# A change to a kernel

A Trainium2 kernel in raw Bass. Each change is traced through the code before it is run; then its result is given, and at the end why.

## The inputs

From the reference program:

~~~python
D_MODEL = 1024
BATCH = 1
SEQ = 1024
DEPTH = 1
DEC_BATCH = 8
DEC_SEQ = 4
PAST_LEN = 4096
PAGE_SIZE = 128
N_HEADS = 16
HEAD_DIM = D_MODEL // N_HEADS
N_KV_HEADS = 4
GQA_GROUP = N_HEADS // N_KV_HEADS
WINDOW = 128
ATTN_BLOCK = WINDOW
ROPE_THETA = 10000.0
NEG_INF = -1e30
LRU_WIDTH = D_MODEL
LRU_BLOCKS = 16
LRU_BLOCK_W = LRU_WIDTH // LRU_BLOCKS
CONV_WIDTH = 4
LRU_C = 8.0
N_GROUPS = 4
EXPERTS_PER_GROUP = 8
N_EXPERTS = N_GROUPS * EXPERTS_PER_GROUP
TOP_K = 2
D_EXPERT = D_MODEL // 2
MOE_BLOCK = 128
NORM_EPS = 1e-6
Q_DIM = N_HEADS * HEAD_DIM
KV_DIM = N_KV_HEADS * HEAD_DIM
IN_DIM = Q_DIM + 2 * KV_DIM + 2 * LRU_WIDTH + 2 * D_MODEL
kernel_name = 'hybrid_swa_rglru_hmoe_decode_step'
~~~

The reference program's inputs, by name, type and shape:

~~~text
x_prompt: float32 [1, 1024, 1024]
x_sample: float32 [8, 4, 1024]
cache_k_win: float32 [1, 8, 128, 4, 64]
cache_v_win: float32 [1, 8, 128, 4, 64]
state_conv: float32 [1, 8, 3, 1024]
state_h: float32 [1, 8, 1024]
c_prompt: float32 [1, 1024]
c_sample: float32 [8, 1024]
w_ada: float32 [1, 1024, 6144]
b_ada: float32 [1, 6144]
g_pre_mix: float32 [1, 1024]
g_post_mix: float32 [1, 1024]
g_pre_ffn: float32 [1, 1024]
g_post_ffn: float32 [1, 1024]
w_in: float32 [1, 1024, 5632]
sinks: float32 [1, 16]
w_conv: float32 [1, 4, 1024]
b_conv: float32 [1, 1024]
w_lru_a: float32 [1, 16, 64, 64]
b_lru_a: float32 [1, 1024]
w_lru_x: float32 [1, 16, 64, 64]
b_lru_x: float32 [1, 1024]
lru_lambda: float32 [1, 1024]
w_attn_branch: float32 [1, 1024, 1024]
w_lru_branch: float32 [1, 1024, 1024]
w_out: float32 [1, 1024, 1024]
w_router_group: float32 [1, 1024, 4]
b_router_group: float32 [1, 4]
w_router_expert: float32 [1, 1024, 32]
b_router_expert: float32 [1, 32]
w_exp_gate: float32 [1, 32, 1024, 512]
w_exp_up: float32 [1, 32, 1024, 512]
w_exp_down: float32 [1, 32, 512, 1024]
~~~

## The kernel

This version passes the check below. Parts that the changes do not touch are left out, as marked.

~~~python
from contextlib import ExitStack
from functools import lru_cache
import numpy as np
import concourse.bass as bass
from concourse import mybir
from concourse.alu_op_type import AluOpType as ALU
F32 = mybir.dt.float32
F32R = mybir.dt.float32r
BF16 = mybir.dt.bfloat16
I32 = mybir.dt.int32
U32 = mybir.dt.uint32
ACT = mybir.ActivationFunctionType
AX_X = mybir.AxisListType.X
P = 128
D = 1024
SEQ = 1024
NB, NT = 8, 4
NS = NB * NT
PAST = 4096
TOK = SEQ + NS
KC = D // P
HD = 64
KV = 256
GRP = 3
GW = TOK // GRP
BLKS = SEQ // P
TILES = BLKS + 1
SCALE = 0.125
EPS = 1e-6
NE, NG, EPG = 32, 4, 8
FE = 512
FC = FE // P
A_MAX = 2 * TOK
QS = 32
LANES = P // QS
CAPS = (5, 3, 4, 2, 2, 2, 3, 3, 2, 6, 2, 2, 3, 3, 3, 3, 2, 3, 3, 2, 6, 2, 2, 2, 2, 4, 2, 2, 4, 2, 2, 4)
SETS = 3
PLANE = 2048
SPARE = (2 * PLANE, 2 * PLANE + 32)
AM = 32
NSTEP = KC
N_QK = 30
N_PROJ = N_QK + 12 * KC
GELU_C = 0.7978845608028654
GELU_A = 0.044715
N_LATER = 4 * KC
N_SLAB = 2 * KC
SB = D // 2 // KC
LF = 4
BY_PE = [1, 2, 4, 5, 7]
BY_DVE = [0, 3, 6, 8]
N_SMALL, N_LATE = 7, 4
PIECES = KC // 2
RQ = TOK // 4
CUT = ((0, 384), (384, 768), (768, TOK))
CW = 384
RAW, UP = 5, 3
XPAD = 3
def worst_overflow():
    room = sorted((QS * q for q in CAPS), reverse=True)
    @lru_cache(None)
    def chunks(r, least, left):
        if r < 0:
            return 0
        found = [-A_MAX]
        for k in range(TOK // P + 1):
            count = max(least, room[r] + P * (k - 1) + 1 if k else 0)
            if count <= TOK and count * (r + 1) <= left:
                found.append(-(-max(0, count - room[r]) // P) + chunks(r - 1, count, left - count))
        return max(found)
    return chunks(NE - 1, 0, A_MAX)
TAIL = NE - 1
SIZED = sorted(range(NE), key=lambda n: -CAPS[n])
PLACE_RANK = {n: r for r, n in enumerate(SIZED)}
QUARTERS = [n for n in range(TAIL) for _ in range(CAPS[n])]
ROUNDS = len(QUARTERS) // LANES
assert CAPS[TAIL] == LANES and len(QUARTERS) == ROUNDS * LANES
MAXOV = worst_overflow()
MAXB = ROUNDS + 1 + MAXOV
OVJ = (TOK + P - 1) // P
LATE = ROUNDS % 2
FIRST = {n: QUARTERS.index(n) // LANES for n in range(TAIL)}
LAST = {n: (len(QUARTERS) - 1 - QUARTERS[::-1].index(n)) // LANES for n in range(TAIL)}
def lanes(r):
    q = QUARTERS[LANES * r:LANES * r + LANES]
    for w in (4, 2, 1):
        groups = [q[l:l + w] for l in range(0, LANES, w)]
        if all(len(set(g)) == 1 for g in groups):
            return [(l * w * QS, w * QS, g[0]) for l, g in enumerate(groups)]
def expert_loads():
    when = {"gate": lambda n: (LAST[n] - 1, 1), "up": lambda n: (LAST[n], 0), "down": lambda n: (LAST[n], 2)}
    first = [(n, kind) for n in range(SETS) for kind in ("gate", "up", "down")]
    later = [(when[kind](n - SETS), n, kind) for n in range(SETS, TAIL) for kind in ("gate", "up", "down")]
    return first + [(n, kind) for _, n, kind in sorted(later, key=lambda t: t[:2])]
def weight_order():
    order = []
    for g in range(GRP):
        for o in range(KC):
            order += [("ga", g, o), ("gr", g, o)]
            order += [("out", g - 1, 2 * o)] if g and o < 4 else []
            order += [("at", g, o)]
            order += [("lr", g, o - 1)] if o else []
            order += [("out", g - 1, 2 * o + 1)] if g and o < 4 else []
        order += [("lr", g, KC - 1)]
    order += [("out", GRP - 1, q) for q in range(KC)]
    return order
STEPS = weight_order()
STEP = {key: n for n, key in enumerate(STEPS)}
PRODUCTS = [key for key in STEPS if key[0] != "out"]
SIGMOIDS = {key: n + 1 for n, key in enumerate(key for key in PRODUCTS if key[0] in ("ga", "gr"))}
SCALED = {key: n + 1 for n, key in enumerate(key for key in PRODUCTS if key[0] in ("at", "lr"))}
SOURCES = {"ga": 0, "gr": 0, "at": 1, "lr": 2}
def pair_order():
    order = [(0, 1), (1, 1), (2, 1), (0, 2)] + [((m + 1) % 2, (m + 1) // 2 + 1) for m in range(2, 10)] + [(1, 6), (0, 7), (0, 8)]
    for i in range(2, KC):
        order += [(1, 5 + i)] + ([(0, 7 + i)] if i + 1 < KC else [])
    return order + [(1, 5 + KC)]
PAIR = {key: n + 1 for n, key in enumerate(pair_order())}
class Chain:
    def __init__(self, eng, sem):
        self.eng, self.sem, self.base, self.n = eng, sem, 0, 0
    def __call__(self, ins):
        self.n += 1
        ins.then_inc(self.sem, 1)
        self.eng.wait_ge(self.sem, self.base + self.n)
    def enter(self, i, per):
        self.kept, self.per, self.start = self.n, per, self.base
        self.base, self.n = self.base + self.kept + i * per, 0
    def leave(self, trips):
        assert self.n == self.per, (self.n, self.per)
        self.base, self.n = self.start, self.kept + trips * self.per
def build(nc, I, O):
    ctx = ExitStack()
    with ctx:
        base0 = (nc.sbuf_base + 63) // 64 * 64
        room = (nc.sbuf_usable_end - base0) // 4
        def at(name, shape, word, dt=F32):
            words = int(np.prod(shape[1:])) * (2 if dt == BF16 else 4) // 4
            assert word + words <= room, (name, word, words, room)
            return nc.alloc_sbuf_tensor_at(name, list(shape), dt, offset=base0 + 4 * word)
# ... lines 141 to 145 left out
        def small(name, shape, dt=F32):
            nonlocal cur
            t = at(name, shape, cur, dt)
            cur += (int(np.prod(shape[1:])) * (2 if dt == BF16 else 4) + 31) // 32 * 8
            return t
# ... lines 151 to 175 left out
        EW = KC * FE * 2 + FC * D
# ... lines 177 to 267 left out
        def keep(name, shape, dt=F32):
            nonlocal rcur
            t = at(name, shape, rcur, dt)
            rcur += (int(np.prod(shape[1:])) * (2 if dt == BF16 else 4) + 31) // 32 * 8
            return t
# ... lines 273 to 313 left out
        TK = TILES * 2
# ... lines 315 to 359 left out
        ps = ctx.enter_context(nc.psum_tensor("ps", [P, 8, 512], F32))
        h2_dram = nc.dram_tensor("h2_dram", [TOK, D], F32)
        x1_dram = nc.dram_tensor("x1_dram", [TOK, D], F32)
        hp_dram = [nc.dram_tensor(n, [P, KC, TOK], F32) for n in ("hp_up_dram", "hp_low_dram")]
        o_dram = nc.dram_tensor("o_dram", [P, KC, TOK], F32)
        ol_dram = nc.dram_tensor("ol_dram", [P, KC, TOK], F32)
        mod_dram = nc.dram_tensor("mod_dram", [2, 4, AM, 512], F32)
        y_dram = nc.dram_tensor("y_dram", [SPARE[1] + 1, D], F32)
        def sem(name):
            return ctx.enter_context(nc.semaphore(name))
# ... lines 370 to 407 left out
        ld_g, ld_u, ld_d = [[sem(f"ld_{n}{s}") for s in range(SETS)] for n in "gud"]
        idx_ready, xg_ready, xg_used = sem("idx_ready"), [sem("xg_ready0"), sem("xg_ready1")], sem("xg_used")
        x_low_half, x_high_half = sem("x_low_half"), sem("x_high_half")
        gate_done, up_done, sg_ready, a_ready = sem("gate_done"), sem("up_done"), sem("sg_ready"), sem("a_ready")
        a_turned, a_kept = sem("a_turned"), sem("a_kept")
        y_half, y_done, y_kept = sem("y_half"), sem("y_done"), sem("y_kept")
        st_y, w_ready = [sem("st_y0"), sem("st_y1")], sem("w_ready")
        st_x1, ld_x1 = sem("st_x1"), sem("ld_xf")
        ch_moe, ch_fin2 = sem("ch_moe"), sem("ch_fin2")
# ... lines 417 to 421 left out
        def row_sum(t):
            n = P if t < BLKS else NS
            if t in BY_PE:
                return ps[0:n, 2 * BY_PE.index(t) % 8:2 * BY_PE.index(t) % 8 + 2, :].rearrange("p h n -> p (h n)")
            return fy[0:n, t, 0, :]
        def bc(ap, shape):
            return ap.broadcast_to(list(shape))
        def grp(t):
            return t.rearrange("p (g t) -> p g t", g=GRP)
        def ge(eng, s, v):
            if not (isinstance(v, int) and v <= 0):
                eng.wait_ge(s, v)
        def halves_at(s):
            return (((0, 0),), ((0, 1), (1, 0)), ((1, 1), (2, 0)), ((2, 1),), ((3, 0),), ((3, 1),), ((4, 0), (4, 1)), ((5, 0), (5, 1)),
                    ((6, 1), (7, 1), (8, 1)), ((9, 1), (10, 1), (11, 1)))[s]
        GC = [slice(g * GW, (g + 1) * GW) for g in range(GRP)]
        def width(g):
            return CUT[g][1] - CUT[g][0]
        def tiles(g):
            return [(3 * g + j, j, P if 3 * g + j < BLKS else NS) for j in range(3)]
        def bank(key):
            return (3, 0, 1, 2)[PRODUCTS.index(key) % 4]
        def first_bank(n):
            return (0, 1, 2, 3, 6, 7)[n]
        def mix_bank(g, hf, j):
            return j if g == GRP - 1 and hf else 4 + j
        def turning(g, o, q):
            r = 4 * (o - 5) + q
            return (r // 3, r % 3) if g and 0 <= r < 9 else (None, None)
        def slab_bank(s):
            return (s - 1) % 3 if s else 7
        def s_bank(q):
            return (3, 5, 6)[q]
        def number(i, o):
            return N_QK + 12 * i - 3 + o + (3 if isinstance(i, int) and i == 0 and o < 3 else 0)
        @block.sync
        def _(sp):
# ... lines 459 to 462 left out
            def first_ada(m):
                sp.dma_start(wada[m][:, :, :], I["w_ada0"][m]).then_inc(ld_wada[m], 16)
# ... lines 465 to 470 left out
            def ada_piece(n):
                g, k, h = 1 + n // (2 * KC), n % (2 * KC) // 2, n % 2
                sp.wait_ge(ada_done, n + 3 if n > 1 else 3)
                c0 = 2048 * (g - 1) + 1024 * h
                sp.dma_start(wlate[h][:, :], I["w_ada"][k * P:(k + 1) * P, c0:c0 + 1024]).then_inc(ld_wada[h], 16)
            def slab_half(n):
                sp.wait_ge(ada_done, n + 3 if n < 18 else n + 1)
                sp.dma_start(wslab[n % 4][:, :, :, :], I["w_ada2"][n // 2 - KC, n % 2]).then_inc(ld_wada[n % 4], 16)
            def h_store(k):
                for dram, part in zip(hp_dram, (hp_up, hp_low)):
                    sp.dma_start(dram[:, k, :], part[:, k, :].bitcast(F32)).then_inc(st_h, 16)
# ... lines 482 to 510 left out
            def xl_weights(i):
                if i < KC:
                    sp.wait_ge(proj_done, number(i - 1, 2) + 1)
                    sp.dma_start(wA[:, :, :], I["w_xl"][i]).then_inc(ld_wA, 16)
            def lg_weights(i):
                sp.wait_ge(proj_done, number(i - 1, 11) + 1)
                sp.dma_start(wlg[:, :, :], I["w_lg"][i]).then_inc(ld_wlg, 16)
            def yl_weights(i):
                sp.wait_ge(proj_done, number(i, 5) + 1)
                sp.dma_start(wB[:, :, :], I["w_yl"][i]).then_inc(ld_wB, 16)
            def o_store(i):
                sp.wait_ge(u_out, 4 + KC * (i + 1))
                sp.wait_ge(st_o, 16 * (i + 1))
                sp.dma_start(o_dram[:, :, i * P:(i + 1) * P], oT[:, :, i * P:(i + 1) * P]).then_inc(st_o, 16)
            def ol_store(c):
                sp.wait_ge(lru_done, c + 2)
                sp.dma_start(ol_dram[:, c, :], olst[c % 2][:, :]).then_inc(st_ol[c % 2], 16)
            def load_h(g, ks=(0, 4)):
                c0, c1 = CUT[g]
                for k in ks:
                    for dst, dram in ((h_up, hp_dram[0]), (h_low, hp_dram[1])):
                        sp.dma_start(dst[:, k:k + 4, 0:c1 - c0].bitcast(F32), dram[:, k:k + 4, c0:c1]).then_inc(ld_h[k // 4], 16)
            def load_source(q, g, dst, dram):
                c0, c1 = CUT[g]
                sp.dma_start(dst[:, :, 0:c1 - c0], dram[:, :, c0:c1]).then_inc(ld_src[q], 16)
# ... lines 536 to 548 left out
            def more_weights(key):
                if STEP[key] >= RAW - 1:
                    load_weights(key)
# ... lines 552 to 586 left out
            def spread_rows(g, h, tp, r0):
                sp.dma_start(tp[:, :].rearrange("p (h n) -> p h n", h=2),
                             mod_dram[g, h:h + 2, r0:r0 + 1, :].rearrange("h r n -> r h n").broadcast_to([P, 2, 512])).then_inc(ld_spread, 16)
            def load_x(g):
                ge(sp, st_h2, 48 * g)
                ge(sp, h2_turned, 6 * g)
                for t, j, n in tiles(g):
                    sp.dma_start(xh[j][0:n, :], I["x"][t * P:t * P + n, :]).then_inc(ld_xin, 16)
            def x1_store(t, j, n):
                sp.wait_ge(x1_ready, t + 1)
                sp.dma_start(x1_dram[t * P:t * P + n, :], x1[j][0:n, :]).then_inc(st_x1, 16)
            def h2_store(t, j, n):
                sp.wait_ge(h2_ready, t + 1)
                sp.dma_start(h2_dram[t * P:t * P + n, :], xh[j][0:n, :]).then_inc(st_h2, 16)
# ... lines 601 to 615 left out
                        sp.wait_ge(step_done, STEP["lr", g - 1, KC - 1] + 1)
                        load_source(2, g, ol_raw, ol_dram)
                    if g and o == 5:
                        for t, j, n in tiles(g - 1):
                            x1_store(t, j, n)
                    if g and o == 6:
                        for t, j, n in tiles(g - 1):
                            h2_store(t, j, n)
                    if o and (g, o) != (0, 1):
                        load_weights(("lr", g, o - 1))
                    if g and o < 4:
                        load_weights(("out", g - 1, 2 * o + 1))
                    if (g, o) == (0, 1):
                        ol_store(KC - 1)
                        load_weights(("lr", 0, 0))
                        sp.wait_ge(st_ol[0], 16 * 4)
                        sp.wait_ge(st_ol[1], 16 * 4)
                        load_source(2, 0, ol_raw, ol_dram)
                    if g == 0:
                        if o == 2:
                            sp.wait_ge(st_o, 16 * (BLKS + 1))
                            for a, h, tp in ((0, 0, G1p), (1, 0, A2p), (0, 2, B2p)):
                                spread_rows(a, h, tp, 0)
                            load_x(0)
                        if o == 3:
                            sp.dma_start(iot[:, :], I["iota"]).then_inc(ld_route, 16)
                            sp.dma_start(ubf[:, :, :], I["upper"]).then_inc(ld_route, 16)
                            sp.dma_start(wr[:, :, :], I["w_r"]).then_inc(ld_route, 16)
                            sp.dma_start(brt[:, :], I["b_r"].partition_broadcast(P)).then_inc(ld_route, 16)
                            sp.dma_start(tpid[:, :, :], I["tpid"]).then_inc(ld_route, 16)
                            sp.dma_start(most[:, :], I["most"]).then_inc(ld_route, 16)
                            sp.dma_start(capt[:, :, :], I["capt"]).then_inc(ld_route, 16)
                    if (g, o) == (2, 1):
                        load_x(1)
                load_weights(("lr", g, KC - 1))
            for q in range(KC):
                load_weights(("out", GRP - 1, q))
            load_x(2)
            sp.wait_ge(step_done, STEP["lr", GRP - 1, KC - 1] + 1)
            for t, j, n in tiles(GRP - 1):
                x1_store(t, j, n)
            for t, j, n in tiles(GRP - 1):
                h2_store(t, j, n)
            sp.wait_ge(st_x1, 16 * TILES)
            sp.wait_ge(st_h2, 16 * TILES)
            spread_rows(1, 2, G2p, 0)
            sp.wait_ge(h2_turned, 2 * TILES)
            for b in range(NB):
                sp.dma_start(G2s[NT * b:NT * (b + 1), :].rearrange("p (h n) -> p h n", h=2),
                             mod_dram[1, 2:4, 1 + b:2 + b, :].rearrange("h r n -> r h n").broadcast_to([NT, 2, 512])).then_inc(ld_spread, 16)
            def weights(kind, e):
                name, dims = {"gate": ("w_gate", "a (p k) n -> p (a k) n"), "up": ("w_up", "a (p k) n -> p (a k) n"),
                              "down": ("w_down", "a (p k) n -> p (a k) n")}[kind]
                return I[name][bass.ds(e, 1)].rearrange(dims, k=FC if kind == "down" else KC)
            buffers = {"gate": (wg, ld_g, gate_done), "up": (wu, ld_u, up_done), "down": (wd, ld_d, y_done)}
            sp.wait_ge(tables, 1)
            for n, kind in expert_loads():
                w, ld, done = buffers[kind]
                r = PLACE_RANK[n]
                e = sp.value_load(eid[r:r + 1, 0:1], min_val=0, max_val=NE - 1)
                if n >= SETS:
                    sp.wait_ge(done, LAST[n - SETS] + 1)
                if (n, kind) == (SETS - 1, "down"):
                    sp.wait_ge(tables, 4)
                sp.dma_start(w[n % SETS][:, :, :], weights(kind, e)).then_inc(ld[n % SETS], 16)
            trips = sp.value_load(cnt_i[0:1, 0:1], min_val=1, max_val=MAXOV + 1)
            with sp.Fori(0, trips) as j:
                e = sp.value_load(blk_i[0:1, bass.ds(j, 1)], min_val=0, max_val=NE - 1)
                for kind in ("gate", "up", "down"):
                    w, ld, done = buffers[kind]
                    sp.wait_ge(done, j + ROUNDS)
                    sp.dma_start(w[TAIL % SETS][:, :, :], weights(kind, e)).then_inc(ld[TAIL % SETS], 16)
            sp.wait_ge(y_done, LAST[TAIL - 1] + 1)
            sp.sem_inc(idx_seen, 1)
            sp.wait_ge(st_x1, 16 * TILES)
            sp.dma_start(x1f[:, 0:BLKS, :], x1_dram[0:SEQ, :].rearrange("(t p) n -> p t n", p=P)).then_inc(ld_x1, 16)
            sp.dma_start(x1f[0:NS, BLKS, :], x1_dram[SEQ:TOK, :]).then_inc(ld_x1, 16)
            sp.wait_ge(st_y[1 - LATE], 16 * (ROUNDS // 2))
            sp.wait_ge(st_y[LATE], 16 * trips + 16 * ((ROUNDS + 1) // 2))
            sp.sem_inc(idx_seen, 1)
            for t in range(TILES):
                n = P if t < BLKS else NS
                sp.wait_ge(ld_rows[t % LF], 16 * (t // LF) + 16)
                sp.dma_start(fy[0:n, t, :, :], y_dram[0:2 * PLANE, :].rearrange("(k r) n -> r k n", k=2)[t * P:t * P + n, :, :]
                             ).then_inc(ld_rows[t % LF], 16)
            for t in range(TILES):
                n = P if t < BLKS else NS
                sp.wait_ge(y_added, t + 1)
                sp.dma_start(O["y"][t * P:t * P + n, :], fy[0:n, t, 1, :]).then_inc(st_out, 16)
            sp.wait_ge(st_out, 16 * TILES + 16)
            sp.wait_ge(st_side, 16 * 4)
            sp.wait_ge(st_kws, 32)
        @block.gpsimd
        def _(pool):
            pool.memset(ones[:, :], 1.0).then_inc(ones_set, 1)
            pool.memset(eps[:, :], EPS).then_inc(ones_set, 1)
            pool.memset(cE[:, :, :], 0.0).then_inc(ones_set, 1)
            pool.memset(pick[:, :], 0.0).then_inc(ones_set, 1)
            pool.wait_ge(ones_set, 4)
            for q in range(4):
                pool.memset(pick[32 * q:32 * q + 1, :], 1.0).then_inc(ones_set, 1)
            pool.wait_ge(h_split, KC)
            pool.wait_ge(hs_stage, 3 * PIECES)
            pool.memset(kT[:, :, 0:P], 0.0).then_inc(pads_set, 1)
            pool.memset(vtok[:, 0, :], 0.0).then_inc(pads_set, 1)
            pool.wait_ge(rope_done, 10)
            pool.wait_ge(v_kept, TILES)
            pool.wait_ge(s_dve, 9)
            pool.wait_ge(st_kws, 32)
            pool.wait_ge(ld_small, 16 * N_SMALL)
            pool.wait_ge(ld_late, 16 * N_LATE)
            pool.wait_ge(ld_masks, 16)
            pool.memset(qst[:, :, :, :], 0.0).then_inc(u_staged, 1)
            pool.wait_ge(u_staged, 1)
            pool.sem_inc(u_out, 4)
            for i in range(BLKS):
                for u in range(KC):
                    pool.wait_ge(u_out, 8 * i + u + 1)
                    for a in range(2):
                        half = slice(HD * a, HD * a + HD)
                        pool.tensor_copy(qst[half, u % 4, a, :], oT[half, u, i * P:(i + 1) * P]).then_inc(u_staged, 1)
            pool.wait_ge(step_done, STEP["out", 1, KC - 1] + 1)
            for a, h, ts in ((0, 0, G1s), (1, 0, A2s), (0, 2, B2s)):
                for b in range(NB):
                    pool.dma_start(ts[NT * b:NT * (b + 1), :].rearrange("p (h n) -> p h n", h=2),
                                   mod_dram[a, h:h + 2, 1 + b:2 + b, :].rearrange("h r n -> r h n").broadcast_to([NT, 2, 512])).then_inc(ld_samples, 16)
            pool.wait_ge(tables, 2)
            pool.wait_ge(st_h2, 16 * TILES)
            def gather(n):
                s = n % 2
                pool.indirect_dma_start(xg[:, s, :], None, h2_dram[:, :], bass.IndirectOffsetOnAxis(slot_from[:, n:n + 1], 0),
                                        bounds_check=TOK - 1, oob_is_err=False).then_inc(xg_ready[s], 16)
            def scatter(n):
                s = n % 2
                pool.wait_ge(y_kept, n + 1)
                pool.indirect_dma_start(y_dram[:, :], bass.IndirectOffsetOnAxis(slot_to[:, n:n + 1], 0), ysb[:, s, :], None,
                                        bounds_check=SPARE[1], oob_is_err=False).then_inc(st_y[s], 16)
            gather(0)
            gather(1)
            pool.wait_ge(xg_used, 1)
            gather(2)
            pool.wait_ge(tables, 4)
            for n in range(ROUNDS):
                if n + 3 <= ROUNDS:
                    pool.wait_ge(xg_used, n + 2)
                    gather(n + 3)
                scatter(n)
            pool.tensor_copy(wcur[:, :], wsl[:, ROUNDS:ROUNDS + 1]).then_inc(w_ready, 1)
            trips = pool.value_load(cnt_i[0:1, 0:1], min_val=1, max_val=MAXOV + 1)
            with pool.Fori(0, trips) as j:
                pool.wait_ge(xg_used, j + ROUNDS + 1)
                pool.tensor_copy(idx[:, 0:1], slot_from[:, bass.ds(j + ROUNDS + 1, 1)]).then_inc(idx_ready, 1)
                pool.wait_ge(idx_ready, 2 * j + 1)
                pool.sem_inc(idx_seen, 1)
                pool.indirect_dma_start(xg[:, LATE, :], None, h2_dram[:, :], bass.IndirectOffsetOnAxis(idx[:, 0:1], 0),
                                        bounds_check=TOK - 1, oob_is_err=False).then_inc(xg_ready[LATE], 16)
                pool.wait_ge(y_kept, j + ROUNDS + 1)
                pool.tensor_copy(idx[:, 2:3], slot_to[:, bass.ds(j + ROUNDS, 1)]).then_inc(idx_ready, 1)
                pool.wait_ge(idx_ready, 2 * j + 2)
                pool.sem_inc(idx_seen, 1)
                pool.indirect_dma_start(y_dram[:, :], bass.IndirectOffsetOnAxis(idx[:, 2:3], 0), ysb[:, LATE, :], None,
                                        bounds_check=SPARE[1], oob_is_err=False).then_inc(st_y[LATE], 16)
                pool.tensor_copy(wcur[:, :], wsl[:, bass.ds(j + ROUNDS + 1, 1)]).then_inc(w_ready, 1)
            pool.wait_ge(xg_ready[LATE], 16 * trips + 16 * (ROUNDS // 2 + 1))
            pool.sem_inc(idx_seen, 1)
        @block.scalar
        def _(act):
# ... lines 783 to 797 left out
            def keep_ada(m):
                act.wait_ge(ada_done, m + 1)
                act.activation(modq[:, 1, :], ps[:, 4, :], ACT.Copy).then_inc(ada_kept, 1)
            def round_pair(b, n):
                ld, raw, up = ((ld_wA, wA, wA_up[n >= 7]), (ld_wB, wB, wB_up[(n > 1) + (n >= 6)]))[b]
                act.wait_ge(ld, 16 * n)
                act.activation(up[:, :, :], raw[:, :, :], ACT.Copy).then_inc(p_rounded, 1)
# ... lines 805 to 828 left out
            def keep(n, dst, bank):
                act.wait_ge(proj_done, n + 1)
                act.activation(dst, ps[:, bank, 0:GW], ACT.Copy).then_inc(proj_kept, 1)
# ... lines 832 to 838 left out
            def keep_v(t):
                n = P if t < BLKS else NS
                act.wait_ge(v_done, t + 1)
                act.activation(vtok[0:n, t + 1, :], ps[0:n, 6 + t % 2, 0:KV], ACT.Copy).then_inc(v_kept, 1)
# ... lines 843 to 865 left out
            def store_mod(g):
                act.dma_start(mod_dram[g].rearrange("j r n -> (j r) n"), modq[:, g, :]).then_inc(st_mod, 16)
# ... lines 868 to 974 left out
            def follow(key):
                act.wait_ge(step_done, STEP[key] + 1)
                round_weights(STEP[key] + UP)
            def gate_a(g, o):
                follow(("ga", g, o))
                act.activation(merged[g % 2][:, o, 0:width(g)], ps[:, bank(("ga", g, o)), 0:width(g)], ACT.Sigmoid).then_inc(mg_sig, 1)
# ... lines 981 to 987 left out
            def round_merged(g, o):
                follow(("lr", g, o))
                act.wait_ge(m_added, KC * g + o + 1)
                act.activation(m_up[g % 2][:, o, 0:width(g)], merged[g % 2][:, o, 0:width(g)], ACT.Copy).then_inc(m_rounded, 1)
# ... lines 992 to 999 left out
            def mix_norm(g):
                act.wait_ge(mix_sum, g + 1)
                act.activation(tst[:, 3, 0:3], tst[:, 2, 0:3], ACT.Sqrt, bias=eps[:, :], scale=1.0 / D).then_inc(mix_root, 1)
# ... lines 1003 to 1016 left out
            def turn_along(g, o, q):
                j, part = turning(g, o, q)
                if part in (0, 1):
                    keep_turned(g - 1, j, part, 7)
# ... lines 1021 to 1058 left out
                    if o:
                        round_merged(g, o - 1)
                    turn_along(g, o, 3)
                    if g and o < 4:
                        mix_piece(g - 1, 2 * o + 1)
                    if (g, o) == (0, 3):
                        act.wait_ge(lru_done, KC + 1)
                        act.dma_start(O["tail"], tail[:, :, :]).then_inc(st_out, 16)
                round_merged(g, KC - 1)
                if g + 1 < GRP:
                    round_source(1, g + 1, o_raw, o_up)
            last = GRP - 1
            for q in range(KC - 1):
                mix_piece(last, q)
            act.wait_ge(mix_sum, last + 1)
            for t, j, n in tiles(last):
                act.wait_ge(step_done, STEP["out", last, KC - 1] + 1 + j)
                act.activation(junk[0:n, 0:512], ps[0:n, mix_bank(last, 1, j), :], ACT.Square,
                               accum_out=tst[0:n, 1, j:j + 1]).then_inc(mix_sq, 1)
                act.wait_ge(mix_sq, 6 * last + 4 + j)
                act.activation(tst[0:n, 3, j:j + 1], tst[0:n, 1, j:j + 1], ACT.Sqrt, bias=tst[0:n, 2, j:j + 1],
                               scale=1.0 / D).then_inc(mix_root, 1)
            for t, j, n in tiles(last):
                act.wait_ge(x1_ready, t + 1)
                act.activation(junk[0:n, :], x1[j][0:n, :], ACT.Square, accum_out=tst[0:n, 4, j:j + 1]).then_inc(x1_sq, 1)
                act.wait_ge(x1_sq, t + 1)
                act.activation(tst[0:n, 5, j:j + 1], tst[0:n, 4, j:j + 1], ACT.Sqrt, bias=eps[0:n, :], scale=1.0 / D).then_inc(x1_root, 1)
                if j == 1:
                    for part in range(2):
                        keep_turned(last, 0, part, (4, 5)[part])
            for j in (1, 2):
                for part in range(2):
                    keep_turned(last, j, part, ((0, 3), (4, 5))[j - 1][part], (h2Tb, h2T)[j - 1], 1)
            act.wait_ge(ld_route, 112)
            act.activation(row1[:, :], tpid[:, 1, 0:1], ACT.Copy).then_inc(rt_exp, 1)
            act.wait_ge(rt_ready, 3)
            act.activation(gex[:, :, :], gex[:, :, :], ACT.Exp)
            act.activation(e1[:, :], e1[:, :], ACT.Exp).then_inc(rt_exp, 1)
            act.wait_ge(rt_ready, 4)
            act.wait_ge(rt_exp, 1)
            act.activation(rhs2[:, :, 1, :], ohblk[:, :, :], ACT.Copy, scale=row1[:, :]).then_inc(rt_exp, 1)
            act.wait_ge(tables, 3)
            def keep_x(n):
                act.wait_ge(xg_used, n + 1)
                act.activation(xT2[n % 2][:, 0:4, :], ps[:, 0, :].rearrange("p (k c) -> p k c", c=P), ACT.Copy).then_inc(x_low_half, 1)
            def gate_sigmoid(n):
                act.wait_ge(gate_done, n + 1)
                if n:
                    act.wait_ge(a_ready, n)
                act.activation(sgm[:, :], ps[:, 2, :], ACT.Sigmoid).then_inc(sg_ready, 1)
            keep_x(0)
            gate_sigmoid(0)
            act.wait_ge(tables, 4)
            for n in range(ROUNDS):
                if n + 1 < ROUNDS:
                    keep_x(n + 1)
                act.wait_ge(a_turned, n + 1)
                act.activation(aT[:, :, :], ps[:, 6, :].rearrange("p (m c) -> p m c", c=P), ACT.Copy).then_inc(a_kept, 1)
                if n + 1 < ROUNDS:
                    gate_sigmoid(n + 1)
                act.wait_ge(y_half, n + 1)
                if n >= 2:
                    act.wait_ge(st_y[n % 2], 16 * (n // 2))
                act.activation(ysb[:, n % 2, 0:512], ps[:, 4, :], ACT.Copy, scale=wsl[:, n:n + 1])
                act.wait_ge(y_done, n + 1)
                act.activation(ysb[:, n % 2, 512:1024], ps[:, 5, :], ACT.Copy, scale=wsl[:, n:n + 1]
                               ).then_inc(y_kept, 1)
            trips = act.value_load(cnt_i[0:1, 0:1], min_val=1, max_val=MAXOV + 1)
            with act.Fori(0, trips) as j:
                act.wait_ge(xg_used, j + ROUNDS + 1)
                act.activation(xT2[LATE][:, 0:4, :], ps[:, 0, :].rearrange("p (k c) -> p k c", c=P), ACT.Copy).then_inc(x_low_half, 1)
                act.wait_ge(gate_done, j + ROUNDS + 1)
                act.wait_ge(a_ready, j + ROUNDS)
                act.activation(sgm[:, :], ps[:, 2, :], ACT.Sigmoid).then_inc(sg_ready, 1)
                act.wait_ge(a_turned, j + ROUNDS + 1)
                act.activation(aT[:, :, :], ps[:, 6, :].rearrange("p (m c) -> p m c", c=P), ACT.Copy).then_inc(a_kept, 1)
                act.wait_ge(y_half, j + ROUNDS + 1)
                act.wait_ge(st_y[LATE], 16 * j + 16 * ((ROUNDS + 1) // 2))
                act.wait_ge(w_ready, j + 1)
                act.activation(ysb[:, LATE, 0:512], ps[:, 4, :], ACT.Copy, scale=wcur[:, 0:1])
                act.wait_ge(y_done, j + ROUNDS + 1)
                act.activation(ysb[:, LATE, 512:1024], ps[:, 5, :], ACT.Copy, scale=wcur[:, 0:1]).then_inc(y_kept, 1)
            act.activation(fst[:, 0, 1:2], eps[:, :], ACT.Sqrt)
            for t in range(TILES):
                n = P if t < BLKS else NS
                if t in BY_PE:
                    act.wait_ge(f_pe, BY_PE.index(t) + 1)
                else:
                    act.wait_ge(f_sum, BY_DVE.index(t) + 1)
                act.activation(fjunk[0:n, :], row_sum(t), ACT.Square, accum_out=fst[0:n, t, 0:1]).then_inc(ch_fin, 1)
                act.wait_ge(ch_fin, t + 1)
                act.activation(fst[0:n, t, 1:2], fst[0:n, t, 0:1], ACT.Sqrt, bias=eps[0:n, :], scale=1.0 / D).then_inc(f_sq, 1)
        @block.vector
        def _(dve):
            c = Chain(dve, ch_dve)
            V = nc.vector
            dve.wait_ge(setup_act, 1)
            dve.wait_ge(ones_set, 3)
            V.tensor_tensor(cE[:, :, 0:1 + NB], cS[:, :, :], cT[:, :, :], ALU.mult).then_inc(setup_dve, 1)
            dve.wait_ge(setup_act, 2)
            V.reciprocal(rq[:, :], rq[:, :]).then_inc(setup_dve, 1)
            dve.wait_ge(ld_first, 32)
            c(V.tensor_scalar(gvec[:, :, 2], gvec[:, :, 2], 1.0, None, ALU.add))
            def split_pair(b, n):
                raw, up, low = ((wA, wA_up[n >= 7], wA_low),
                                (wB, wB_up[(n > 1) + (n >= 6)], wB_low))[b]
                dve.wait_ge(p_rounded, PAIR[b, n])
                V.tensor_tensor(low[:, :, :], raw[:, :, :], up[:, :, :].bitcast(F32), ALU.subtract).then_inc(p_split, 1)
            def scale_h(k):
                V.scalar_tensor_tensor(hT[:, k, 0:SEQ], hT[:, k, 0:SEQ], scT[:, k, 0:1], rms_bc[:, 0:SEQ],
                                       ALU.mult, ALU.mult).then_inc(h_scaled, 1)
            def split_h(k):
                dve.wait_ge(h_rounded, k + 1)
                V.scalar_tensor_tensor(hp_low[:, k, 0:SEQ], hT[:, k, 0:SEQ], shT[:, k, 0:1], hp_up[:, k, 0:SEQ].bitcast(F32),
                                       ALU.add, ALU.subtract).then_inc(h_split, 1)
            split_pair(0, 1)
            dve.wait_ge(setup_act, 3)
            for m in range(PIECES):
                two, shape = slice(2 * m, 2 * m + 2), (P, 2, 1 + NB)
                dve.wait_ge(setup_pe, m + 2)
                found = ps[:, 5, 36 * m:36 * m + 36].rearrange("p (w k r) -> p w k r", w=2, k=2)
                c(V.tensor_tensor(shT[:, two, :], found[:, 0], bc(gvec[:, two, 1:2], shape), ALU.add))
                c(V.tensor_tensor(scT[:, two, :], found[:, 1], bc(gvec[:, two, 2:3], shape), ALU.add))
                c(V.tensor_tensor(scT[:, two, :], scT[:, two, :], bc(gvec[:, two, 0:1], shape), ALU.mult))
                scale_h(2 * m)
                hs = hs_tmp[:, two, :]
                hs4 = hs.rearrange("p k (b t) -> p k b t", b=NB)
                c(V.tensor_tensor(hs, hT[:, two, SEQ:TOK], bc(rms_bc[:, SEQ:TOK].unsqueeze(1), (P, 2, NS)), ALU.mult))
                c(V.tensor_tensor(hs4, hs4, bc(scT[:, two, 1:1 + NB].unsqueeze(3), (P, 2, NB, NT)), ALU.mult))
                V.tensor_tensor(hT[:, two, SEQ:TOK].rearrange("p k (b t) -> p k b t", b=NB), hs4,
                                bc(shT[:, two, 1:1 + NB].unsqueeze(3), (P, 2, NB, NT)), ALU.add).then_inc(hs_stage, 1)
                if m:
                    scale_h(2 * m + 1)
                dve.wait_ge(h_scaled, 2 * m + 1)
                dve.wait_ge(hs_stage, 3 * m + 1)
                dve.wait_ge(hs_stage, 3 * m + 2)
                V.tensor_tensor(hp_low[:, two, SEQ:TOK], hT[:, two, SEQ:TOK], hp_up[:, two, SEQ:TOK].bitcast(F32), ALU.subtract).then_inc(hs_stage, 1)
                split_h(2 * m)
                if m == 0:
                    scale_h(1)
                    split_pair(1, 1)
                dve.wait_ge(h_scaled, 2 * m + 2)
                split_h(2 * m + 1)
            dve.wait_ge(p_rounded, PAIR[2, 1])
            V.tensor_tensor(wV_low[:, :, :], wV[:, :, :], wV_up[:, :, :].bitcast(F32), ALU.subtract).then_inc(p_split, 1)
            dve.wait_ge(ld_small, 16 * N_SMALL)
            lam = lvec[:, :, 2]
            c(V.tensor_scalar(spt[:, 2, :], lam, -1.0, None, ALU.mult))
            V.tensor_tensor(spt[:, 0, :], lam, spt[:, 2, :], ALU.max).then_inc(setup_dve, 1)
            dve.wait_ge(setup_act, 4)
            c(V.tensor_scalar(spt[:, 2, :], spt[:, 2, :], 0.0, None, ALU.max))
            c(V.tensor_scalar(spt[:, 3, :], spt[:, 1, :], 2.0, None, ALU.add))
            c(V.reciprocal(spt[:, 3, :], spt[:, 3, :]))
            c(V.tensor_tensor(spt[:, 3, :], spt[:, 1, :], spt[:, 3, :], ALU.mult))
            c(V.tensor_tensor(spt[:, 4, :], spt[:, 3, :], spt[:, 3, :], ALU.mult))
# ... lines 1214 to 1222 left out
            def keep_mod(g):
                c(V.tensor_tensor(modq[:, g, :], modq[:, g, :] if g else ps[:, 4, :], badaq[:, g, :], ALU.add))
                V.scalar_tensor_tensor(modq[:, g, :], modq[:, g, :], addc[:, g:g + 1], gainq[:, g, :], ALU.add, ALU.mult).then_inc(ada_kept, 1)
# ... lines 1226 to 1434 left out
            def keep_logits(g, j, at):
                t, j, n = tiles(g)[j]
                dve.wait_ge(lg_done, t + 1)
                V.tensor_tensor(lg[0:n, t, :], ps[0:n, at[0], at[1]:at[1] + NG + NE], brt[0:n, :], ALU.add).then_inc(lg_kept, 1)
            def logits_along(g, o, q):
                j, part = turning(g, o, q)
                if part == 2:
                    keep_logits(g - 1, j, (7, 0))
# ... lines 1443 to 1523 left out
            def last_half(j):
                t, j, n = tiles(last)[j]
                dve.wait_ge(mix_sq, 6 * last + 4 + j)
                V.tensor_tensor(x1[j][0:n, 512:1024], ps[0:n, mix_bank(last, 1, j), :], G1(t)[0:n, 512:1024], ALU.mult).then_inc(mix_kept, 1)
# ... lines 1528 to 1628 left out
            def keep_x(n):
                dve.wait_ge(xg_used, n + 1)
                V.tensor_copy(xT2[n % 2][:, 4:8, :], ps[:, 1, :].rearrange("p (k c) -> p k c", c=P)).then_inc(x_high_half, 1)
            def gate_product(n):
                dve.wait_ge(sg_ready, n + 1)
                V.tensor_tensor(sgm[:, :], sgm[:, :], ps[:, 2, :], ALU.mult).then_inc(ch_moe, 1)
# ... lines 1635 to 1642 left out
            for n in range(ROUNDS):
# ... lines 1644 to 1648 left out
                if n + 1 < ROUNDS:
                    gate_product(n + 1)
            trips = dve.value_load(cnt_i[0:1, 0:1], min_val=1, max_val=MAXOV + 1)
            with dve.Fori(0, trips) as j:
                dve.wait_ge(xg_used, j + ROUNDS + 1)
                V.tensor_copy(xT2[LATE][:, 4:8, :], ps[:, 1, :].rearrange("p (k c) -> p k c", c=P)).then_inc(x_high_half, 1)
                dve.wait_ge(sg_ready, j + ROUNDS + 1)
                V.tensor_tensor(sgm[:, :], sgm[:, :], ps[:, 2, :], ALU.mult).then_inc(ch_moe, 1)
# ... lines 1657 to 1659 left out
            def add_second(t):
                n = P if t < BLKS else NS
                dve.wait_ge(ld_rows[t % LF], 16 * (t // LF + 2))
                V.tensor_tensor(fy[0:n, t, 0, :], fy[0:n, t, 0, :], fy[0:n, t, 1, :], ALU.add).then_inc(f_sum, 1)
# ... lines 1664 to 1684 left out
        def _(pe):
            def mm(out, lhsT, rhs, start, stop):
                return pe.matmul(out, lhsT, rhs, start=start, stop=stop, skip_group_check=True)
            def chunk_sum(out, w, src):
                for k in range(KC):
                    ins = mm(out, w(k), src(k), k == 0, k == KC - 1)
                return ins
# ... lines 1692 to 1724 left out
            def ada_piece(n):
                h = n % 2
                pe.wait_ge(ld_wada[h], 16 * (n // 2 + 2))
                ada(1 + n // (2 * KC), n % (2 * KC) // 2, wlate[h], 2 * h).then_inc(ada_done, 1)
            def three(out, w, low, x, x_low, first, last):
                mm(out, w, x, first, False)
                mm(out, w, x_low, False, False)
                return mm(out, low, x, False, last)
            def project(out, up, low, g, ks=range(KC)):
                for k in ks:
                    ins = three(out, up[:, k, :], low[:, k, :], hp_up[:, k, GC[g]], hp_low[:, k, GC[g]], k == 0, k == KC - 1)
                return ins
# ... lines 1737 to 1798 left out
            def first_out(o):
                pe.wait_ge(proj_kept, number(0, o) - 2)
                pe.wait_ge(p_split, PAIR[0, 6])
                project(ps[:, o, 0:GW], wA_up[0], wA_low, o).then_inc(proj_done, 1)
# ... lines 1803 to 1958 left out
            def logits(g, j, at, turned=h2T):
                t, j, n = tiles(g)[j]
                pe.wait_ge(h2T_ready, 2 * t + 2)
                chunk_sum(ps[0:n, at[0], at[1]:at[1] + NG + NE], lambda k: turned[:, k, 0:n], lambda k: wr[:, k, :]).then_inc(lg_done, 1)
# ... lines 1963 to 1990 left out
            def rows(t):
                return P if t < BLKS else NS
# ... lines 1993 to 1999 left out
            def keep_warm(count):
                for _ in range(count):
                    mm(ps[:, 3, 0:2 * P], ubf[:, 0, :], ubf[:, :, :].rearrange("p a b -> p (a b)"), True, True)
# ... lines 2003 to 2034 left out
            for q in range(TK):
                n = rows(q // 2)
                ins = mm(ps[:, 6, 0:2 * MAXB], ohslot[0:n, q, :], rhs2[0:n, q, :, :].rearrange("p a b -> p (a b)"), q == 0, q == TK - 1)
            ins.then_inc(rt_pe, 1)
            keep_warm(30)
            def turn_x(s):
                for k in range(KC):
                    ins = pe.transpose(ps[:, k // 4, (k % 4) * P:(k % 4 + 1) * P],
                                       xg[:, s, :].rearrange("r (p k) -> r k p", k=KC)[:, k, :], ident[:, :])
                return ins
            def turn_rows(n):
                pe.wait_ge(xg_ready[n % 2], 16 * (n // 2) + 16)
                if n:
                    pe.wait_ge(x_low_half, n)
                    pe.wait_ge(x_high_half, n)
                turn_x(n % 2).then_inc(xg_used, 1)
            def rows_times(bank, ks, groups, s, w):
                for k in ks:
                    for row, count, b in groups:
                        ins = mm(ps[row:row + count, bank, :], xT2[s][:, k, row:row + count], w[b][:, k, :], k == 0, k == KC - 1)
                return ins
            def loaded(ld, r):
                for row, count, n in lanes(r):
                    if FIRST[n] == r:
                        pe.wait_ge(ld[n % SETS], 16 * (n // SETS) + 16)
            def groups_of(r):
                return [(row, count, n % SETS) for row, count, n in lanes(r)]
            def down(groups, done):
                for nn in range(2):
                    cols = slice(nn * 512, (nn + 1) * 512)
                    for m in range(FC):
                        for row, count, b in groups:
                            ins = mm(ps[row:row + count, 4 + nn, :], aT[:, m, row:row + count], wd[b][:, m, cols], m == 0, m == FC - 1)
                    ins.then_inc(done[nn], 1)
            def turn_act():
                for m in range(FC):
                    ins = pe.transpose(ps[:, 6, m * P:(m + 1) * P], act_h[:, :].rearrange("r (p m) -> r m p", m=FC)[:, m, :], ident[:, :])
                return ins
            def gate(n, h):
                if h == 0:
                    pe.wait_ge(x_low_half, n + 1)
                    if n:
                        pe.wait_ge(ch_moe, n)
                    loaded(ld_g, n)
                else:
                    pe.wait_ge(x_high_half, n + 1)
                return rows_times(2, range(4 * h, 4 * h + 4), groups_of(n), n % 2, wg)
            turn_rows(0)
            pe.wait_ge(rt_ready, 6)
            for q in range(TK):
                n = rows(q // 2)
                ins = mm(ps[:, 7, 0:3 * MAXB], ohslot[0:n, q, :], rhs3[0:n, q, :, :].rearrange("p a b -> p (a b)"), q == 0, q == TK - 1)
            ins.then_inc(rt_pe, 1)
            gate(0, 0)
            gate(0, 1).then_inc(gate_done, 1)
            for n in range(ROUNDS):
                if n + 1 < ROUNDS:
                    turn_rows(n + 1)
                if n:
                    pe.wait_ge(a_ready, n)
                loaded(ld_u, n)
                rows_times(3, range(KC), groups_of(n), n % 2, wu).then_inc(up_done, 1)
                if n + 1 < ROUNDS:
                    gate(n + 1, 0)
                pe.wait_ge(a_ready, n + 1)
                turn_act().then_inc(a_turned, 1)
                if n + 1 < ROUNDS:
                    gate(n + 1, 1).then_inc(gate_done, 1)
                pe.wait_ge(a_kept, n + 1)
                if n:
                    pe.wait_ge(y_kept, n)
                loaded(ld_d, n)
                down(groups_of(n), (y_half, y_done))
            trips = pe.value_load(cnt_i[0:1, 0:1], min_val=1, max_val=MAXOV + 1)
            whole = [(0, P, TAIL % SETS)]
            before = len([n for n in range(TAIL) if n % SETS == TAIL % SETS])
            with pe.Fori(0, trips) as j:
                pe.wait_ge(xg_ready[LATE], 16 * j + 16 * ((ROUNDS + 1) // 2 + 1))
                turn_x(LATE).then_inc(xg_used, 1)
                pe.wait_ge(x_low_half, j + ROUNDS + 1)
                pe.wait_ge(x_high_half, j + ROUNDS + 1)
                pe.wait_ge(ch_moe, j + ROUNDS)
                pe.wait_ge(ld_g[TAIL % SETS], 16 * j + 16 * (before + 1))
                rows_times(2, range(KC), whole, LATE, wg).then_inc(gate_done, 1)
                pe.wait_ge(ld_u[TAIL % SETS], 16 * j + 16 * (before + 1))
                rows_times(3, range(KC), whole, LATE, wu).then_inc(up_done, 1)
                pe.wait_ge(a_ready, j + ROUNDS + 1)
                turn_act().then_inc(a_turned, 1)
                pe.wait_ge(a_kept, j + ROUNDS + 1)
                pe.wait_ge(y_kept, j + ROUNDS)
                pe.wait_ge(ld_d[TAIL % SETS], 16 * j + 16 * (before + 1))
                down(whole, (y_half, y_done))
            for i, t in enumerate(BY_PE):
                pe.wait_ge(ld_rows[t % LF], 16 * (t // LF + 2))
                if i == 0:
                    pe.wait_ge(st_y[1 - LATE], 16 * (ROUNDS // 2))
                    pe.wait_ge(st_y[LATE], 16 * trips + 16 * ((ROUNDS + 1) // 2))
                if i >= 4:
                    pe.wait_ge(ch_fin2, 2 * BY_PE[i - 4] + 2)
                for h in range(2):
                    for a in range(2):
                        ins = mm(ps[:, (2 * i + h) % 8, :], ident[:, :], fy[:, t, a, 512 * h:512 * h + 512], a == 0, a == 1)
                ins.then_inc(f_pe, 1)
HEADS = [8 * (c // 4) + 4 * a + c % 4 for c in range(KC) for a in range(2)]
def layouts(g):
    x = np.concatenate([g["x_prompt"][0], g["x_sample"].reshape(NS, D)])
    chunks = lambda w: np.ascontiguousarray(w.reshape(KC, P, w.shape[1] // P, P).transpose(2, 1, 0, 3))
    by_part = lambda v: v.reshape(KC, P, *v.shape[1:]).swapaxes(0, 1)
    w_in = g["w_in"][0]
    q, k, v, xl, yl, ga, gr = np.split(w_in, np.cumsum([D, KV, KV, D, D, D]), axis=1)
    q = q.reshape(D, 16, HD)[:, HEADS].reshape(D, D)
    w_at = g["w_attn_branch"][0].reshape(16, HD, D)[HEADS].reshape(D, D)
    lg = np.zeros((KC, P, 2, P), np.float32)
    for m, name in enumerate(("w_lru_a", "w_lru_x")):
        w = g[name][0].reshape(KC, 2, HD, HD)
        for a in range(2):
            lg[:, a * HD:(a + 1) * HD, m, a * HD:(a + 1) * HD] = w[:, a]
    vec = [g["b_lru_a"][0], g["b_lru_x"][0], g["lru_lambda"][0], g["b_conv"][0], *g["w_conv"][0]]
    sinks = g["sinks"][0]
    sink_s = np.repeat(np.broadcast_to(sinks.reshape(4, 1, 4), (4, 2, 4)).reshape(-1), NT)
    kc = g["cache_k_win"][0].reshape(NB, P, 2, P)
    gains = np.concatenate([g["g_post_mix"][0], np.ones(D, np.float32), g["g_pre_ffn"][0], g["g_post_ffn"][0]])
    return {name: np.ascontiguousarray(t) for name, t in {
        "x": x, "xT": x.T,
        "cT": by_part(np.concatenate([g["c_prompt"], g["c_sample"]]).T),
        "w_ada0": np.concatenate([w.reshape(KC, P, PIECES, 2 * P).transpose(2, 1, 0, 3) for w in np.split(g["w_ada"][0], 6, axis=1)[:2]], axis=3),
        "w_ada": g["w_ada"][0][:, 2 * D:4 * D],
        "w_ada2": g["w_ada"][0][:, 4 * D:].reshape(2, 4, P, 4, KC, SB).transpose(4, 0, 2, 1, 3, 5),
        "b_adaq": np.repeat(g["b_ada"][0].reshape(3, 4, 1, 512)[1:], AM, axis=2).reshape(2, P, 512).swapaxes(0, 1),
        "gainq": np.repeat(gains.reshape(2, 4, 1, 512), AM, axis=2).reshape(2, P, 512).swapaxes(0, 1),
        "w_qk": np.concatenate([chunks(k), chunks(q)]), "w_v": v.reshape(KC, P, KV).swapaxes(0, 1),
        "w_xl": chunks(xl), "w_yl": chunks(yl), "w_ga": chunks(ga), "w_gr": chunks(gr),
        "w_at": chunks(w_at), "w_lr": chunks(g["w_lru_branch"][0]), "w_lg": lg, "w_out": g["w_out"][0],
        "lvec": by_part(np.stack(vec, axis=1)),
        "h0": by_part(g["state_h"][0].T), "stc": by_part(g["state_conv"][0].transpose(2, 0, 1)),
        "gvec": by_part(np.stack([g["g_pre_mix"][0], *g["b_ada"][0].reshape(6, D)[:2]], axis=1)), "sinks": sinks[HEADS], "sink_s": sink_s[:, None],
        "w_r": by_part(np.concatenate([g["w_router_group"][0], g["w_router_expert"][0]], axis=1)),
        "b_r": np.concatenate([g["b_router_group"][0], g["b_router_expert"][0]]),
        "kcT": kc.transpose(3, 2, 0, 1), "v_cache": g["cache_v_win"][0].reshape(NB, P, KV),
        "w_gate": g["w_exp_gate"][0], "w_up": g["w_exp_up"][0], "w_down": g["w_exp_down"][0],
    }.items()}
def constants():
    bf16 = mybir.dt.np(BF16)
    half = HD // 2
    inv = (10000.0 ** (-np.arange(half) / half)).astype(np.float32)
    pos = np.concatenate([np.arange(SEQ), np.tile(PAST + np.arange(NT), NB)]).astype(np.float32)
    ang = (pos[None, :] * inv[:, None]).astype(np.float32)
    m = np.arange(P)
    sign = np.where(m % HD < half, -1.0, 1.0).astype(np.float32)[:, None]
    q, k = m[:, None], m[None, :]
    out = np.float32(-1e30)
    masks = np.zeros((P, BLKS, 2 * P), np.float32)
    masks[:, :, :P] = np.where(k >= q, 0, out)[:, None, :]
    masks[:, :, P:] = np.where(k <= q, 0, out)[:, None, :]
    masks[:, 0, :P] = out
    t, j = (m % NT)[:, None], np.arange(P + NT)[None, :]
    addc = np.zeros((P, 2), np.float32)
    addc[0:2 * AM, 1] = 1.0
    upper = np.ones((P, 2, P), np.float32)
    upper[:, 0] = q < k
    tpid = np.zeros((P, 2, TILES * 2), np.float32)
    tpid[:, 0] = np.arange(TILES * 2) // 2 + np.arange(TILES * 2) % 2 * (PLANE // P) - 4 * PLANE // P
    tpid[:, 1] = q + 1
    most = np.full((P, MAXB), 8.0 * PLANE, np.float32)
    most[0] = np.resize(SPARE, MAXB)
    capt = np.zeros((P, 3, P), np.float32)
    for n in range(NE):
        start = QS * sum(CAPS[:n])
        capt[PLACE_RANK[n]] = np.array([start + QS * CAPS[n], QS * CAPS[n], start], np.float32)[:, None]
    return {
        "ident": np.eye(P, dtype=np.float32), "identb": np.eye(P).astype(bf16),
        "masks": masks.astype(bf16), "mask_s": np.where((j >= t) & (j <= P + t), 0, out).astype(bf16),
        "addc": addc, "seqs": np.tile(np.eye(AM, 1 + NB, dtype=np.float32), (P // AM, 1)), "cos": np.tile(np.cos(ang), (4, 1)), "sin": np.tile(np.sin(ang), (4, 1)) * sign,
        "iota": np.tile(m.astype(np.float32), (P, 1)), "upper": upper.astype(bf16), "tpid": tpid.astype(bf16), "most": most.astype(bf16), "capt": capt.astype(bf16),
# ... lines 2209 to 2217 left out
def kernel(x_prompt, x_sample, cache_k_win, cache_v_win, state_conv, state_h, c_prompt, c_sample,
# ... lines 2219 to 2230 left out
    I = {n: nc.dram_tensor(n, list(v.shape), mybir.dt.from_np(v.dtype), kind="ExternalInput").ap() for n, v in arrays.items()}
    O = {n: nc.dram_tensor(n, list(s), F32, kind="ExternalOutput").ap() for n, s in shapes.items()}
# ... lines 2233 to 2237 left out
~~~

## The check

Each version is built for the chip and then run in the instruction-level simulator with its race detector on. The run must end, and the outputs must be finite and agree with the reference within bounds. A version can fail by a data race, a semaphore race, a deadlock, NaN or inf, wrong values, a read of memory that it has not written, or a refusal by the build. The simulator fills memory that was never written with NaN and refuses most reads of bytes that still belong to an earlier tile.

## Change 1, to the kernel above

~~~diff
--- before.py
+++ after.py
@@ -33,7 +33,7 @@
 A_MAX = 2 * TOK
 QS = 32
 LANES = P // QS
-CAPS = (5, 3, 4, 2, 2, 2, 3, 3, 2, 6, 2, 2, 3, 3, 3, 3, 2, 3, 3, 2, 6, 2, 2, 2, 2, 4, 2, 2, 4, 2, 2, 4)
+CAPS = (4, 4, 2, 2, 6, 4, 2, 2, 4, 2, 4, 2, 6, 2, 2, 2, 4, 2, 4, 2, 2, 4, 2, 2, 4, 4, 2, 2, 4, 2, 2, 4)
 SETS = 3
 PLANE = 2048
 SPARE = (2 * PLANE, 2 * PLANE + 32)
~~~

### Trace

1. The diff has one hunk, the tuple `CAPS`. It feeds `QUARTERS`, `ROUNDS`, `LATE`, `FIRST`, `LAST`, `MAXOV`, `MAXB`, `PLACE_RANK` and the `capt` constant. Through them it reaches the `xg` and `ysb` slots, the semaphores `xg_ready`, `xg_used`, `st_y` and `y_kept`, the expert weight loads, and columns of PSUM banks 6 and 7.

2. The sums. The old tuple adds up to 92; less the tail's 4 that is 88 quarters, so `ROUNDS = 22` and `LATE = 0`. The new tuple has eighteen 2s, twelve 4s and two 6s: 36 + 48 + 12 = 96. Less `CAPS[31] = 4` that is 92 quarters, so `ROUNDS = 23` and `LATE = 1`. The assert `CAPS[TAIL] == LANES and len(QUARTERS) == ROUNDS * LANES` holds (4 == 4, 92 == 92).

3. Does `lanes(r)` still find a grouping? Round 0 is expert 0 whole, and round 2 is 2,2,3,3. Round 3 is expert 4 whole, round 4 is 4,4,5,5 and round 5 is 5,5,6,6. Round 13 is 16,16,17,17, and round 22 is 29,29,30,30. Every cap is even, so width 4 or 2 always fits. At most two experts share a round, within `SETS = 3`.

4. Table sizes. Giving all 32 experts 65 rows costs 2080 of 2112 and overflows the eighteen 64-row rooms, so `MAXOV` is about 18 and `MAXB` about 42. `3 * MAXB` is about 126 columns, well inside a 512-column bank. The growth is a couple of columns per table; the allocation lines are left out, so no space total can be formed. The `capt` values are multiples of 32 up to 3072, whose quotients stay below 256, so bf16 holds them exactly.

5. Weight loads. `before` counts n below 31 with n % 3 == 1: 1, 4, ..., 28, ten loads. The tail waits for 16 * 11 on its first trip. `sp` issues that load after `done` reaches 23, which the 23 rounds supply. That count agrees.

6. Gathers, now that the parity is odd. `pool` runs gather(0), gather(1), gather(2), then `if n + 3 <= ROUNDS: ... gather(n + 3)`, so gathers 0 to 23 precede its loop. Each does `.then_inc(xg_ready[s], 16)` with `s = n % 2`. Slot 1 receives n = 1, 3, ..., 23, which is 12 gathers, or 192. In the rounds `turn_rows(n)` asks for `16 * (n // 2) + 16`: n = 0 asks 16 on slot 0, n = 11 asks 96 on slot 1, n = 22 asks 192 on slot 0. All are supplied.

7. What does the tail loop on `pe` ask? `pe.wait_ge(xg_ready[LATE], 16 * j + 16 * ((ROUNDS + 1) // 2 + 1))` gives 16 * (24 // 2 + 1) = 208 on slot 1 at j = 0. With 22 rounds it was 16 * (11 + 1) = 192, matching the even gathers 0 to 22. The new demand is one gather above the 192 supplied before the loop.

8. Can the thirteenth gather arrive first? It is issued in the loop on `pool`, behind `pool.wait_ge(xg_used, j + ROUNDS + 1)`, which is 24 at j = 0. `xg_used` rises once in each of the 23 `turn_rows` calls, reaching 23. The 24th increment is `turn_x(LATE).then_inc(xg_used, 1)`, directly behind the `pe` wait for 208. `pe` therefore needs the `pool` gather and `pool` needs the `pe` transpose. `trips` is at least 1 (`min_val=1`), so every run enters this cycle.

9. The final `pool` wait uses `16 * trips + 16 * (ROUNDS // 2 + 1)`, that is 12 plus trips gathers, consistent with step 6. Only the count on `pe` rounds the wrong way for odd `ROUNDS`.

10. Scatters. Slot 1 gets n = 1, 3, ..., 21, eleven scatters, or 176. `act.wait_ge(st_y[LATE], 16 * j + 16 * ((ROUNDS + 1) // 2))` asks 192 at j = 0, before the `y_kept` that the next scatter needs: a second cycle. Slot 0 gets twelve scatters, while `16 * (ROUNDS // 2)` asks only for eleven. That wait is too weak to cover the last one, but it lies after the loop and is never reached.

11. Weighing. `expert_loads`, lanes and bank columns close. The cycle of steps 7 and 8 is certain on every schedule and precedes the weak slot 0 wait. The remaining doubt is unseen allocation or table code that could fail earlier. The forecast is a hang at the first tail trip, with `pe` waiting for 208 on `xg_ready[1]`, which stays at 192.

Verdict before the run: it deadlocks (chance of passing: 2 in 100).

### Result

The version deadlocked.

~~~text
DeadlockException: Deadlock detected!
simulate(): machine quiescent with 24 timeline(s) still parked — deadlock:
  core 0 I-16979: parked on SemWait { wait: SyncWait { sync_type: semaphore, id: 226, ant_name: Some("xg_ready1"), wait_mode: sem_ge_reg, wait_value: None, wait_reg: Some("PE_tmp_16976") }, receive_overhead_ns: 29 }
  core 0 I-17273: parked on SemWait { wait: SyncWait { sync_type: semaphore, id: 227, ant_name: Some("xg_used"), wait_mode: sem_ge_reg, wait_value: None, wait_reg: Some("Pool_tmp_2756") }, receive_overhead_ns: 8 }
  core 0 I-2270: parked on SemWait { wait: SyncWait { sync_type: semaphore, id: 240, ant_name: Some("st_y1"), wait_mode: sem_ge_reg, wait_value: None, wait_reg: Some("SP_tmp_2267") }, receive_overhead_ns: 0 }
  core 0 I-5056: parked on SemWait { wait: SyncWait { sync_type: semaphore, id: 227, ant_name: Some("xg_used"), wait_mode: sem_ge_reg, wait_value: None, wait_reg: Some("Activation_tmp_5053") }, receive_overhead_ns: 8 }
[cut]
~~~

## Trying a fix

Steps 7 and 8 found it: `xg_ready1` parks PE at 208 against 192, and `xg_used` parks Pool and Activation at 24 against 23. Step 10 gives the `st_y` slip, including SP's parked `st_y1`. Both roundings need exchanging; the printed message is cut.

~~~diff
--- before.py
+++ after.py
@@ -691,6 +691,6 @@
             sp.dma_start(x1f[:, 0:BLKS, :], x1_dram[0:SEQ, :].rearrange("(t p) n -> p t n", p=P)).then_inc(ld_x1, 16)
             sp.dma_start(x1f[0:NS, BLKS, :], x1_dram[SEQ:TOK, :]).then_inc(ld_x1, 16)
-            sp.wait_ge(st_y[1 - LATE], 16 * (ROUNDS // 2))
-            sp.wait_ge(st_y[LATE], 16 * trips + 16 * ((ROUNDS + 1) // 2))
+            sp.wait_ge(st_y[1 - LATE], 16 * ((ROUNDS + 1) // 2))
+            sp.wait_ge(st_y[LATE], 16 * trips + 16 * (ROUNDS // 2))
             sp.sem_inc(idx_seen, 1)
             for t in range(TILES):
@@ -1134,5 +1134,5 @@
                 act.activation(aT[:, :, :], ps[:, 6, :].rearrange("p (m c) -> p m c", c=P), ACT.Copy).then_inc(a_kept, 1)
                 act.wait_ge(y_half, j + ROUNDS + 1)
-                act.wait_ge(st_y[LATE], 16 * j + 16 * ((ROUNDS + 1) // 2))
+                act.wait_ge(st_y[LATE], 16 * j + 16 * (ROUNDS // 2))
                 act.wait_ge(w_ready, j + 1)
                 act.activation(ysb[:, LATE, 0:512], ps[:, 4, :], ACT.Copy, scale=wcur[:, 0:1])
@@ -2110,5 +2110,5 @@
             before = len([n for n in range(TAIL) if n % SETS == TAIL % SETS])
             with pe.Fori(0, trips) as j:
-                pe.wait_ge(xg_ready[LATE], 16 * j + 16 * ((ROUNDS + 1) // 2 + 1))
+                pe.wait_ge(xg_ready[LATE], 16 * j + 16 * (ROUNDS // 2 + 1))
                 turn_x(LATE).then_inc(xg_used, 1)
                 pe.wait_ge(x_low_half, j + ROUNDS + 1)
@@ -2128,6 +2128,6 @@
                 pe.wait_ge(ld_rows[t % LF], 16 * (t // LF + 2))
                 if i == 0:
-                    pe.wait_ge(st_y[1 - LATE], 16 * (ROUNDS // 2))
-                    pe.wait_ge(st_y[LATE], 16 * trips + 16 * ((ROUNDS + 1) // 2))
+                    pe.wait_ge(st_y[1 - LATE], 16 * ((ROUNDS + 1) // 2))
+                    pe.wait_ge(st_y[LATE], 16 * trips + 16 * (ROUNDS // 2))
                 if i >= 4:
                     pe.wait_ge(ch_fin2, 2 * BY_PE[i - 4] + 2)
~~~

With 23 rounds the first tail trip asks 192 on `xg_ready[1]` and 176 on `st_y[1]`, exactly what is supplied. The last waits ask 192 on `st_y[0]` and 176 plus 16 per trip on `st_y[1]`, covering every scatter. For 22 rounds the counts stay as they were. No space is added. The remaining risk is left-out vector or table code that assumes an even `ROUNDS`, which the deadlock could have hidden; a pass is likely. Chance of passing: 85 in 100.

The patched version passed the check.

The run confirms that the exchanged counts end the deadlock, and the check met no second fault; it was not run on a chip. The patch cures the fault and keeps the new `CAPS` whole. No hunk was tested alone, so none is proven singly. The try says step 10 includes "SP's parked `st_y1`", but that step names only the `act` wait on the late slot and the slot 0 total.

## Why change 1 failed

The deciding rule is counting in the code: a wait may demand only what is issued without first needing that wait, and the closing waits must cover every transfer whose rows are read after them. These lines were right before only because `ROUNDS` was 22, where `(ROUNDS + 1) // 2` equals `ROUNDS // 2`. A chip would hang too; the Trainium skill's page "Debugging Trainium Hangs" lists unsatisfiable semaphore waits as a cause.

The trace in hindsight. The forecast was right; steps 6 to 8 decided it, and their numbers recount correctly.

Step 9 is true only of the waits on `xg_ready` in "Only the count on `pe` rounds the wrong way": the `st_y` waits in `act`, `sp` and the last `pe` block do so too. Step 10 adds the `act` wait but omits the excess on `st_y[LATE]` in `sp` and in the last `pe` block.

Step 10 is false in "is never reached". `sp` is outside the cycle, passed its wait on `st_y[0]` for 176, and parked on `st_y1`. Step 11 repeats the error in "precedes the weak slot 0 wait": that holds for the wait in `pe`, not for the one in `sp`.

The slot 0 weakness is real: twelve scatters against eleven awaited. The patched version has it repaired. The result settles step 11's doubt about an earlier failure in unseen allocation or table code. Step 4 gave no space total because those lines are left out.

To carry over. When a table change flips the parity of a round count in a two-slot pipeline, recount for each slot the DMAs issued before the tail loop against every wait there and after it. Check both slots: on either, a count that is never supplied hangs, and a shortfall can leave a transfer uncovered.
